# A change to a kernel

A Trainium2 kernel in raw Bass. Each change is traced through the code before it is run; then its result is given, and at the end why.

## The inputs

From the reference program:

~~~python
D_MODEL = 1024
BATCH = 1
SEQ = 128
DEPTH = 2
DEC_BATCH = 1
DEC_SEQ = 256
PAST_LEN = 128
GRID_W = 64
EPS = 1e-6
CONV_CH = 512
CONV_WIDTH = 31
N_Q_HEADS = 8
N_KV_HEADS = 2
Q_PER_KV = N_Q_HEADS // N_KV_HEADS
HEAD_DIM = 128
Q_BLOCK = 128
ROPE_THETA = 10000.0
ATTN_WIDTH = N_Q_HEADS * HEAD_DIM
KV_WIDTH = N_KV_HEADS * HEAD_DIM
IN0_WIDTH = 2 * CONV_CH + ATTN_WIDTH + 2 * KV_WIDTH
OUT0_WIDTH = CONV_CH + ATTN_WIDTH
SPLIT0 = [CONV_CH, 2 * CONV_CH, 2 * CONV_CH + ATTN_WIDTH, 2 * CONV_CH + ATTN_WIDTH + KV_WIDTH]
RET_HEADS = 8
RET_DK = 128
RET_DV = 256
RET_CHUNK = 128
RET_QK_WIDTH = RET_HEADS * RET_DK
RET_V_WIDTH = RET_HEADS * RET_DV
IN1_WIDTH = 2 * RET_QK_WIDTH + 3 * RET_V_WIDTH
SPLIT1 = [RET_QK_WIDTH, 2 * RET_QK_WIDTH, 2 * RET_QK_WIDTH + RET_V_WIDTH, 2 * RET_QK_WIDTH + 2 * RET_V_WIDTH]
N_GROUPS = 4
EXPERTS_PER_GROUP = 4
N_EXPERTS = N_GROUPS * EXPERTS_PER_GROUP
EXPERT_FF = 512
TOP_K = 2
~~~

The reference program's inputs, by name, type and shape:

~~~text
x_prompt: float32 [1, 128, 1024]
x_sample: float32 [1, 256, 1024]
cache_k0: float32 [1, 2, 128, 128]
cache_v0: float32 [1, 2, 128, 128]
state_ret_fwd1: float32 [1, 8, 128, 256]
state_ret_bwd1: float32 [1, 8, 128, 256]
c: float32 [1, 1024]
c_ctx: float32 [1024]
norm_mix_g0: float32 [1024]
mod_w0: float32 [1024, 6144]
mod_b0: float32 [6144]
in_w0: float32 [1024, 2560]
conv_w0: float32 [31, 512]
conv_b0: float32 [512]
conv_norm_g0: float32 [512]
conv_norm_b0: float32 [512]
q_norm_g0: float32 [128]
k_norm_g0: float32 [128]
out_w0: float32 [1536, 1024]
norm_ffn_g0: float32 [1024]
moe_grp_w0: float32 [1024, 4]
moe_grp_b0: float32 [4]
moe_rtr_w0: float32 [4, 1024, 4]
moe_rtr_b0: float32 [4, 4]
moe_w_gate0: float32 [16, 1024, 512]
moe_w_up0: float32 [16, 1024, 512]
moe_w_down0: float32 [16, 512, 1024]
norm_mix_g1: float32 [1024]
mod_w1: float32 [1024, 6144]
mod_b1: float32 [6144]
in_w1: float32 [1024, 8192]
ret_decay_fwd1: float32 [8]
ret_decay_bwd1: float32 [8]
out_w1: float32 [2048, 1024]
norm_ffn_g1: float32 [1024]
moe_grp_w1: float32 [1024, 4]
moe_grp_b1: float32 [4]
moe_rtr_w1: float32 [4, 1024, 4]
moe_rtr_b1: float32 [4, 4]
moe_w_gate1: float32 [16, 1024, 512]
moe_w_up1: float32 [16, 1024, 512]
moe_w_down1: float32 [16, 512, 1024]
final_norm_g: float32 [1024]
~~~

## The kernel

This version passes the check below. Parts that the changes do not touch are left out, as marked.

~~~python
from contextlib import ExitStack
import numpy as np
import concourse.bass as bass
from concourse import mybir
F32 = mybir.dt.float32
I32 = mybir.dt.int32
U32 = mybir.dt.uint32
ALU = mybir.AluOpType
ACT = mybir.ActivationFunctionType
AX = mybir.AxisListType.X
P = 128
D = 1024
KD = D // P
TT = 3
NT = TT * P
# ... lines 16 to 34 left out
PAIRS = NE // 2
FF = 512
CAP = 64
OVC = CAP // 2
OVS = (NT - CAP) // OVC
OVG = 5
MORE = 10
DIRECT = PAIRS - 2
BY_ROWS = (4, 5)
UROWS = 2 * OVC
YROWS = (DIRECT + MORE) * P
# ... lines 46 to 88 left out
    for n in range(3 * TAPS):
        for b in range(3):
            if n == PRE_TAPS * b:
                left[b] = 0
        b = min((b for b in left if left[b] < TAPS), key=lambda b: (b == prior, left[b], b))
        order.append((b, left[b]))
        left[b] += 1
        prior = b
    return order
TAP_ORDER = plan_taps()
STREAM, PLACE = [], []
MOE_SLOTS = ((2, 3, 6, 7, 4, 0, 5, 1), (4, 6, 2, 0, 5, 7, 3, 1))
APART = NSLOT
LANDING = 6 * DIRECT - 2
TERMS, SUMS = 1, 2
HALF = 256
def moe_slots(order):
    n = len(order)
    return [order[(c if c < LANDING + n else c + 1) % n] for c in range(6 * PAIRS - 1)]
def put_moe(layer):
    places = dict(zip(range(1, 6 * PAIRS), moe_slots(MOE_SLOTS[layer])))
    places[0] = APART
    for c in [*range(1, NSLOT + 1), 0, *range(NSLOT + 1, 6 * PAIRS)]:
        STREAM.append(("moe", layer, c))
        PLACE.append(places[c])
def plan_stream():
    def put(kind, layer, chunks, slots):
        for i, c in enumerate(chunks):
            STREAM.append((kind, layer, c))
            PLACE.append(slots[i % len(slots)])
    use = [("mod", 0, c) for c in range(MODS)] + [("in", 0, 0), ("in", 0, 1)]
    for n in range(3 * TT):
        use += [("in", 0, 2 + n // TT)] + MODS_BEHIND[n]
    use += MODS_ATTENTION + [("out", 0, c) for c in (1, 2, 0)]
    first = sorted(set(use), key=use.index)
    done = {key: max(n for n, k in enumerate(use) if k == key) for key in first}
    held = [None] * 5
    for key in first:
        i = min(range(5), key=lambda i: -1 if held[i] is None else done[held[i]])
        held[i] = key
        put(key[0], key[1], [key[2]], [i])
    put_moe(0)
    seen = []
    for kind, step, _ in RET:
        key = ("in", 1, step) if kind == "job" else ("out", 1, step) if kind == "out" else None
        if key and key not in seen:
            seen.append(key)
    for n, (kind, layer, c) in enumerate(seen):
        put(kind, layer, [c], [TERMS if n == len(seen) - 1 else (3, 0)[n % 2]])
    put_moe(1)
plan_stream()
INDEX = {key: i for i, key in enumerate(STREAM)}
USES = [sum(PLACE[j] == PLACE[i] for j in range(i)) for i in range(len(STREAM))]
BEFORE = [max([j for j in range(i) if PLACE[j] == PLACE[i]], default=None) for i in range(len(STREAM))]
JOBS = {}
for _c, _k in ((0, CB), (1, CB), (2, TT), (3, TT), (4, TT)):
    for _t in range(_k):
        JOBS[(0, _c, _t)] = len(JOBS) + 1
for _kind, _s, _t in RET:
    if _kind == "job":
        JOBS[(1, _s, _t)] = len(JOBS) + 1
JOBS0 = 2 * CB + 3 * TT
MOD_COLS = (5, 0)
FIRST_MOD, FIRST_COLS = 6, 0
def mod_bank(g):
    return 6 + g % 2 if g < 4 else 1 + g % 2
FIRST_BANKS = ((1, 2, 3), (7, 4, 5))
GLU_BANK = ((6, 1, 2, 3), (0, 4, 5, 7))
# ... lines 157 to 163 stand in the diff
def turn_bank(s, t, half):
    if s in NORM_BANKS:
        return NORM_BANKS[s][t] + half
    if s == 0:
        return FIRST_BANKS[half][t]
    return SECOND_BANKS[t][half]
def sel_count(l, p):
    return sum(BY_ROWS[:l]) + p + 1
def rows_count(l, p):
    return sum(PAIRS - n for n in BY_ROWS[:l]) + p - BY_ROWS[l] + 1
def rows_buffer(l, p):
    return (p - BY_ROWS[l]) % 2
def rows_landed(l, p):
    pairs = [(m, q) for m in range(l + 1) for q in range(BY_ROWS[m], PAIRS) if m < l or q <= p]
    return 16 * sum(rows_buffer(*pair) == rows_buffer(l, p) for pair in pairs)
def unit_counts(l, p):
    n, d = OVS * (PAIRS * l + p), OVS * (2 * l + max(p - DIRECT, 0))
    return [n * STEPS[0][i] + d * (STEPS[1][i] - STEPS[0][i]) for i in range(3)] + [n - d, (OVS + 1) * (PAIRS * l + p)]
PLAIN = ("q0",)
STEPS1 = [st for kind, st, t in RET if kind == "job" and t == 0 and st not in PLAIN]
PAIR_NO = {st: n for n, st in enumerate(STEPS1)}
def bank_uses(ev):
    kind, st, t = ev
    if kind == "job" and st in PAIR_NO and t:
        return [("prod", st, 0), ("prod", st, 1)] if t == 1 else [("prod", st, 2)]
    return [ev] if kind in ("job", "out") else []
JOB_EVENTS = [e for e in RET if e[0] == "job"]
OUT_EVENTS = [e for e in RET if e[0] == "out"]
SHARED = [use for e in RET for use in bank_uses(e)]
ROPES = [e for e in JOB_EVENTS if e[1][0] in "qk" and e[2] > 0]
UNTIL = {e: n for n, e in enumerate(SHARED)}
COPIED = [e for e in JOB_EVENTS if e[2] == 0 or e[1] in PLAIN or (e[1][0] in "fb" and e[2] == 2)]
COPY_NO = {e: n + 1 for n, e in enumerate(COPIED)}
OUT_NO = {e: n + 1 for n, e in enumerate(OUT_EVENTS)}
ROPE_NO = {e: n + 1 for n, e in enumerate(ROPES)}
ROPED = {e: sum(r in RET[:RET.index(e)] for r in ROPES) for e in OUT_EVENTS}
LAST_JOB = JOBS[(1,) + JOB_EVENTS[-1][1:]]
def backbone_kernel(nc, x_in, cst, par, fgain, cache_k, cache_v, st_in, mod_w, in_w, out_w, w_gate,
                    w_up, w_down, y_out, new_k, new_v, st_out):
    with ExitStack() as ctx:
        def sb(name, shape, dt=F32):
            return ctx.enter_context(nc.sbuf_tensor(name, shape, dt))[:]
        def sem(name):
            return ctx.enter_context(nc.semaphore(name))
        PS = ctx.enter_context(nc.psum_tensor("PS", [P, 8, 512], F32))
        ring = sb("ring", [P, NRING * SLOT])
        x = sb("x", [P, TT, D])
        hT = sb("hT", [P, KD, NT])
        gate_row = sb("gate_row", [P, 2, D])
        C = sb("C", [P, C_ALL])
        V = sb("V", [P, V_ALL])
        cond = sb("cond", [P, KD, 32])
        modc = sb("modc", [P, 2, 48, 2])
        gain = sb("gain", [P, 4, KD, 2])
        stat = sb("stat", [P, 64])
        counts = sb("counts", [P, PAIRS], I32)
        idx = sb("idx", [P, PAIRS], U32)
        idx2 = sb("idx2", [P, 2, TT], U32)
        brow = sb("brow", [P, PAIRS], I32)
        AREA = LOW + 2 * SLOT
        area = sb("area", [P, AREA])
        ident, ones = C[:, C_ID:C_ID + P], C[:, C_ONE:C_ONE + P]
        eps = C[:, C_EPS:C_EPS + 1]
        iota_cap = C[:, C_IOTA:C_IOTA + CAP]
        def slot(i):
            if i < NRING:
                return ring[:, i * SLOT:(i + 1) * SLOT]
            o = LOW + (i - NRING) * SLOT
# ... lines 232 to 245 left out
        yd = nc.dram_tensor("yd", [YROWS + OVS * UROWS, D], F32).ap()
# ... lines 247 to 261 left out
        over = y_ov[:, 0:TT * NE * OVS].rearrange("p (a b) -> p a b", b=OVS)
        more = y_ov[:, 512:512 + PAIRS * OVS].rearrange("p (a b) -> p a b", b=OVS)
# ... lines 264 to 311 left out
        sumsq, rms, xn_ready, xnT_mm, hT_dve, hT_act, x_ready = map(sem, (
            "sumsq", "rms", "xn_ready", "xnT_mm", "hT_dve", "hT_act", "x_ready"))
# ... lines 314 to 324 left out
        sel_ready, idx_mm, idx_ready, h_stored, gath_mm, gath_copied, egate_mm, eup_mm, silu_done, hid_ready = map(sem, (
            "sel_ready", "idx_mm", "idx_ready", "h_stored", "gath_mm", "gath_copied", "egate_mm", "eup_mm", "silu_done",
            "hid_ready"))
# ... lines 328 to 342 left out
        ov_pe, ov_act, ov_dve, ov_key, ov_stored = map(sem, ("ov_pe", "ov_act", "ov_dve", "ov_key", "ov_stored"))
        ov_picks = sem("ov_picks")
# ... lines 345 to 357 left out
        def need(eng, s, value):
            if not isinstance(value, int) or value > 0:
                eng.wait_ge(s, value)
# ... lines 361 to 385 left out
        def _(sp):
# ... lines 387 to 417 left out
            for i, (kind, l, c) in enumerate(STREAM):
# ... lines 419 to 436 left out
                else:
                    if c == 0:
                        sp.wait_ge(x_ready, TT * (2 * l + 1))
                        for half, dst in enumerate((gate_row, G)):
# ... lines 441 to 454 left out
        def _(pe):
# ... lines 456 to 481 left out
            def modulation(l, chunks):
                for c in chunks:
# ... lines 484 to 486 left out
                    if part == 0:
                        need(pe, mod_copied, g if g > 1 else 0)
# ... lines 489 to 579 left out
            for n in range(3 * TT):
# ... lines 581 to 584 left out
                need(pe, qkT_copied, n - 2)
                heads = range(4 * c, 4 * c + 4) if c < 2 else range(QH, HQK)
                for i, hd in enumerate(heads):
# ... lines 588 to 595 left out
            for u in range(TT * QH + 3):
                if u < TT * QH:
                    t, hd = u // QH, u % QH
                    need(pe, exp_done, u - 1)
# ... lines 600 to 605 left out
                if 2 <= u < TT * QH + 2:
                    w = u - 2
                    pe.wait_ge(pr_ready, w + 1)
                    need(pe, prT_copied, w - 1)
# ... lines 610 to 612 left out
                if u >= 3:
# ... lines 614 to 616 left out
                    if w % 4 == 0:
                        need(pe, o_copied, w // 4)
                    tiles = [0] if t == 0 else [1, 2, 3]
                    for i, kt in enumerate(tiles):
# ... lines 621 to 666 left out
            def experts(l):
# ... lines 668 to 730 left out
                    for i in range(4):
                        mm = pe.transpose(PS[:, 4, i * P:(i + 1) * P], hid[:, i * P:(i + 1) * P], ident)
                    return mm
                def down(p):
                    W = [[], []]
                    for part in range(2):
                        w = here(6 * p + 4 + part)
                        for half in range(2):
                            for k in range(2):
                                for e in range(2):
                                    mm = pe.matmul(PS[64 * e:64 * e + 64, 5 + half, :], hidT[:, 2 * part + k, 64 * e:64 * e + 64],
                                                   w[e][k][:, half * 512:half * 512 + 512],
                                                   start=part == 0 and k == 0, stop=part == 1 and k == 1)
                            if part == 1:
                                mm.then_inc(down_mm, 1)
                        if part == 0:
                            mm.then_inc(down_half, 1)
                        W = [W[e] + w[e] for e in range(2)]
                    return W
                def gather(half, pick):
                    for i in range(4):
                        k = 4 * half + i
                        for t in range(TT):
                            mm = pe.matmul(PS[:, 2 + half, i * P:(i + 1) * P], h[:, t, k * P:(k + 1) * P],
                                           pick[:, t, :], start=t == 0, stop=t == TT - 1)
                    return mm
                def turn_picks(pick):
                    for t in range(TT):
                        mm = pe.transpose(PS[:, 7, t * P:(t + 1) * P], pick[:, t, :], ident)
                    return mm
                def scatter(p, n):
                    t, half = BACK[n]
                    return pe.matmul(PS[:, BACK_BANK[p - DIRECT][n], :], selT[:, t, :],
                                     ygate[cnd(t)][:, half * 512:half * 512 + 512], start=True, stop=True)
                def up_few(j, W):
                    for k in range(KD):
                        for half in range(2):
                            for e in range(2):
                                o = 64 * half + OVC * e
                                mm = pe.matmul(PS[o:o + OVC, j, 0:HALF], gT_few[:, k, OVC * e:OVC * e + OVC],
                                               W[e][k][:, half * HALF:half * HALF + HALF], start=k == 0, stop=k == KD - 1)
                    return mm
                def down_few(W):
                    for k in range(4):
                        for half in range(2):
                            for e in range(2):
                                o = 64 * half + OVC * e
                                mm = pe.matmul(PS[o:o + OVC, 5, :], hidT[:, k % 2, 64 * (k // 2) + OVC * e:64 * (k // 2) + OVC * e + OVC],
                                               W[e][k][:, half * 512:half * 512 + 512], start=k == 0, stop=k == 3)
                    return mm
                def unit(p, a, b, c, e, W):
                    pe.wait_ge(ov_picks, e + 1)
                    for k in range(KD):
                        for t in range(TT):
                            mm = pe.matmul(PS[:, 2, k * UROWS:(k + 1) * UROWS], h[:, t, k * P:(k + 1) * P],
                                           sel_ov[:, t, 0:UROWS], start=t == 0, stop=t == TT - 1)
                    mm.then_inc(ov_pe, 1)
                    pe.wait_ge(ov_act, b + 1)
                    if p >= DIRECT:
                        pe.wait_ge(x_added, 6 * (2 * l + p - DIRECT) + 6)
                    up_few(0, W[0:2]).then_inc(ov_pe, 1)
                    up_few(1, W[2:4]).then_inc(ov_pe, 1)
                    if p >= DIRECT:
                        pe.wait_ge(ov_dve, c + 1)
                        turn_picks(sel_ov).then_inc(ov_pe, 1)
                    pe.wait_ge(ov_dve, c + (1 if p < DIRECT else 2))
                    for i in range(2):
                        mm = pe.transpose(PS[:, 4, i * P:(i + 1) * P], hid[:, i * P:(i + 1) * P], ident)
                    mm.then_inc(ov_pe, 1)
                    pe.wait_ge(ov_act, b + 3)
# ... lines 801 to 814 stand in the diff
                    da, db, dc = STEPS[direct]
                    d = 2 * l + p - DIRECT
                    if p == 2:
                        pe.wait_ge(gate_copied, 4 * s + 4)
                    mm, W = up(0, p, gate_half)
                    mm.then_inc(egate_mm, 1)
                    mm, w = up(1, p, up_half)
                    mm.then_inc(eup_mm, 1)
                    W += w
                    next_tokens(p, 0)
                    if direct:
                        need(pe, x_added, 6 * d)
                        need(pe, ov_dve, c)
                        pe.wait_ge(selw_ready, d + 1)
                        turn_picks(sel).then_inc(selT_mm, 1)
                    if p == 0:
                        pe.wait_ge(counts_ready, l + 1)
                    n = pe.value_load(counts[0:1, p:p + 1], min_val=0, max_val=NT)
                    pe.wait_ge(hid_ready, g + 1)
                    hid_turn().then_inc(hidT_mm, 1)
                    next_tokens(p, 1)
                    if BY_ROWS[l] <= p + 3 < PAIRS:
                        token_rows(p + 3)
                    if p == 1:
                        gate_rows(s, (0, 1, 2, 3), [0])
                        pe.wait_ge(gath_copied, 2 * g + 4)
                        gate_rows(s, (0, 1, 2, 3), [1])
                    pe.wait_ge(hidT_copied, g + 1)
                    need(pe, y_copied, 2 * (DIRECT * l + min(p, DIRECT)))
                    need(pe, ov_act, b)
                    W += down(p)
                    if direct:
                        pe.wait_ge(selT_copied, d + 1)
                        if p == DIRECT:
                            pe.wait_ge(gath_copied, 2 * g + 4)
                        for n6 in range(2 * TT):
                            if n6 < 3 or n6 == 4:
                                pe.wait_ge(y_gated, 4 * d + (1, 2, 3, 0, 4)[n6])
                            scatter(p, n6).then_inc(scat_mm, 1)
                    with pe.If(n < CAP + 1):
                        need(pe, ov_pe, a)
                        pe.sem_inc(ov_pe, da * OVS)
                    with pe.Else():
                        if p + 1 < PAIRS:
                            pe.wait_ge(gath_copied, 2 * g + 4)
                        if direct:
                            pe.wait_ge(x_added, 6 * d + 2)
                        else:
                            pe.wait_ge(y_copied, 2 * (DIRECT * l + p) + 2)
                        with pe.Fori(0, OVS // OVG) as v:
                            with pe.If(n > v * (OVG * OVC) + CAP):
                                with pe.Fori(0, OVG) as u:
                                    with pe.If(n > v * (OVG * OVC) + u * OVC + CAP):
                                        unit(p, v * (OVG * da) + u * da + a, v * (OVG * db) + u * db + b,
                                             v * (OVG * dc) + u * dc + c, v * OVG + u + e, W)
                                    with pe.Else():
                                        pe.wait_ge(ov_pe, v * (OVG * da) + u * da + a)
                                        pe.sem_inc(ov_pe, da)
                                    pe.nop()
                            with pe.Else():
                                pe.wait_ge(ov_pe, v * (OVG * da) + a)
                                pe.sem_inc(ov_pe, OVG * da)
                            pe.nop()
                    pe.nop()
                pe.wait_ge(sel_ready, sel_count(l, 0))
                gather(0, sel).then_inc(gath_mm, 1)
                pe.wait_ge(counts_ready, l + 1)
                gather(1, sel).then_inc(gath_mm, 1)
                for p in range(PAIRS):
# ... lines 884 to 908 left out
            for ev in RET:
# ... lines 910 to 934 left out
                elif kind == "job":
                    i = INDEX[("in", 1, a)]
                    arrived(pe, i)
                    if a == "q0":
                        if b == 1:
                            turn_tile(2, 2)
                        elif b == 0:
                            pe.wait_ge(x_ready, 2 * TT)
# ... lines 943 to 956 left out
                elif kind == "turn":
# ... lines 958 to 961 left out
                    for t in range(TT):
                        for j, src in enumerate((qtok, ktok)):
                            need(pe, turn_copied, 6 * a + 2 * t + j - 1 if t else 0)
# ... lines 965 to 967 left out
                elif kind == "A":
# ... lines 969 to 971 left out
                    need(pe, yr_ready, TT * a)
# ... lines 973 to 979 left out
                    for i, t in enumerate((0, 0, 1, 2)):
# ... lines 981 to 984 left out
                elif kind == "B":
# ... lines 986 to 988 left out
                    need(pe, mixT_copied, 2 * sum(e[0] == "C" for e in RET[:RET.index(ev)]))
# ... lines 990 to 1014 left out
        def _(act):
# ... lines 1016 to 1027 left out
            def norm_stats(s, t):
# ... lines 1029 to 1032 left out
                else:
                    act.wait_ge(x_ready, TT * (s - 1) + t + 1)
# ... lines 1035 to 1037 left out
            def last_stats(s):
# ... lines 1039 to 1043 left out
                act.wait_ge(x_ready, TT * s)
# ... lines 1045 to 1083 left out
            act.sem_inc(ov_stored, 16)
# ... lines 1085 to 1099 left out
            for n in range(3 * TT):
# ... lines 1101 to 1116 left out
                for i, hd in enumerate(heads):
# ... lines 1118 to 1142 left out
            for u in range(TT * QH + 3):
                if u < TT * QH:
                    n = P if u < QH else 3 * P
                    act.wait_ge(s_max, u + 1)
                    need(act, prT_mm, u - 2)
# ... lines 1148 to 1172 left out
            def experts(l):
# ... lines 1174 to 1186 left out
                def copy2(dst, bank):
                    for half in range(2):
                        a = act.activation(dst[:, half * 512:half * 512 + 512], PS[:, bank + half, :], ACT.Copy)
# ... lines 1190 to 1196 left out
                def unit(p, a, b, at, stored, n, bound):
                    act.wait_ge(ov_pe, a + 1)
                    act.activation(gT_few.rearrange("p a b -> p (a b)"), PS[:, 2, :], ACT.Copy).then_inc(ov_act, 1)
                    act.wait_ge(ov_pe, a + 2)
                    act.activation(sgate[:, 0:HALF], PS[:, 0, 0:HALF], ACT.Silu).then_inc(ov_act, 1)
                    with act.If(n < bound):
                        act.sem_inc(expert_free[0], 2)
                        act.wait_ge(ov_pe, a + 3)
                        act.sem_inc(expert_free[1], 2)
                    act.wait_ge(ov_pe, a + 4)
                    if p >= DIRECT:
                        act.activation(selT.rearrange("p a b -> p (a b)"), PS[:, 7, 0:NT], ACT.Copy)
                        act.wait_ge(ov_pe, a + 5)
                    act.activation(hidT[:, 0:2, :].rearrange("p a b -> p (a b)"), PS[:, 4, 0:HALF], ACT.Copy).then_inc(ov_act, 1)
                    if p < DIRECT:
                        act.wait_ge(ov_pe, a + 5)
# ... lines 1213 to 1218 left out
                    else:
                        act.wait_ge(ov_pe, a + 6)
                        act.sem_inc(ov_act, 1)
# ... lines 1222 to 1224 left out
                def pair(p):
                    g, direct = base + p, p >= DIRECT
                    a, b, c, o, _ = unit_counts(l, p)
                    da, db, dc = STEPS[direct]
                    d = 2 * l + p - DIRECT
# ... lines 1230 to 1233 left out
                    with act.If(n < CAP + 1):
                        act.wait_ge(gate_half, g + 1)
                        act.sem_inc(expert_free[0], 1)
                        act.wait_ge(egate_mm, g + 1)
                        act.sem_inc(expert_free[0], 1)
                        act.activation(sgate, PS[:, 0, :], ACT.Silu).then_inc(silu_done, 1)
                        act.wait_ge(up_half, g + 1)
                        act.sem_inc(expert_free[1], 1)
                        act.wait_ge(eup_mm, g + 1)
                        act.sem_inc(expert_free[1], 1)
# ... lines 1244 to 1248 left out
                    if direct:
# ... lines 1250 to 1260 left out
                    if direct:
                        act.wait_ge(down_mm, 2 * g + 2)
                    else:
                        need(act, pair_stored, 16 * (DIRECT * l + p))
# ... lines 1265 to 1268 left out
                        act.wait_ge(y_copied, 2 * (DIRECT * l + p) + 2)
# ... lines 1270 to 1274 left out
                    with act.If(n > CAP):
                        unit(p, a, b, at + P, 32 * o + 16, n, CAP + OVC + 1)
                        with act.If(n < CAP + OVC + 1):
                            act.wait_ge(ov_act, b + db)
                            act.sem_inc(ov_act, db * (OVS - 1))
                            if not direct:
                                act.wait_ge(ov_stored, 32 * o + 48)
                                act.sem_inc(ov_stored, 32 * (OVS - 1))
                        with act.Else():
                            with act.Fori(1, OVS) as u:
                                with act.If(n > u * OVC + CAP):
                                    unit(p, u * da + a, u * db + b, at + u * UROWS + P, u * 32 + 32 * o + 16, n,
                                         u * OVC + CAP + OVC + 1)
                                with act.Else():
                                    act.wait_ge(ov_act, u * db + b)
                                    act.sem_inc(ov_act, db)
                                    if not direct:
                                        act.wait_ge(ov_stored, u * 32 + 32 * o + 16)
                                        act.sem_inc(ov_stored, 32)
                                act.nop()
                        act.sem_inc(expert_free[2], 2)
                    with act.Else():
                        need(act, ov_act, b)
                        act.sem_inc(ov_act, db * OVS)
                        if not direct:
                            act.wait_ge(ov_stored, 32 * o + 16)
                            act.sem_inc(ov_stored, 32 * OVS)
# ... lines 1302 to 1312 left out
            def copy_products(a):
                n, part = PAIR_NO[a], int(a[1])
                if a[0] == "q":
                    need(act, mix_ready, 4 * part)
                elif a[0] == "k":
                    need(act, kd_ready, 4 * part)
                elif a[0] == "v":
                    need(act, rB_mm, TT * 2 * (part - 1))
                else:
                    need(act, mix_ready, 2 * (part - 1))
                act.wait_ge(prod_mm, 2 * n + 1)
                need(act, sums_done, 6 * n - 4)
# ... lines 1325 to 1344 left out
            for ev in RET:
# ... lines 1346 to 1352 left out
                elif kind == "job" and ev in COPY_NO:
                    act.wait_ge(proj_mm, JOBS[(1, a, b)])
                    bank, part = UNTIL[ev] % 3, int(a[1])
                    if a == "f1" and b == 0:
                        act.wait_ge(gate_mm, 12)
                    if a[0] == "q":
                        need(act, mix_ready, 4 * part)
# ... lines 1360 to 1362 left out
                    if a[0] in "fb":
                        dst = sg1[part % 2][:, "fb".index(a[0]), :, :]
                        need(act, mix_ready, 2 * (part - 1))
                    if a[0] == "v":
                        need(act, rB_mm, TT * 2 * (part - 1))
                    if a[0] == "k":
                        need(act, kd_ready, 4 * part)
                    act.activation(dst[:, b, :], PS[:, bank, :],
# ... lines 1371 to 1373 left out
                elif kind == "turn":
                    for t in range(TT):
                        for j, dst in enumerate((q1T, k1T)):
# ... lines 1377 to 1379 left out
                elif kind == "A":
                    act.wait_ge(rA_mm, 3 * a + 2)
                    need(act, state_out, 32 * a)
# ... lines 1383 to 1398 left out
                elif kind == "C":
                    o = 2 * (a % 2)
                    if a % 2 == 0:
                        need(act, out_mm, 6 + 6 * (a // 2) if a else 0)
# ... lines 1403 to 1419 left out
        def _(pool):
# ... lines 1421 to 1427 left out
            for j in range(1, TAPS):
                need(pool, pool_chain, 2 * (j - 2) + 1 if j > 2 else 0)
# ... lines 1430 to 1434 left out
            def experts(l):
# ... lines 1436 to 1449 left out
                pool.wait_ge(pair_stored, 16 * DIRECT * (l + 1))
                pool.wait_ge(ov_stored, 32 * OVS * DIRECT * (l + 1) + 16)
                pool.wait_ge(expert_free[2], 2 * (base + DIRECT))
# ... lines 1453 to 1458 left out
            for i in range(MORE):
                pool.dma_start(yd[(DIRECT + i) * P:(DIRECT + i + 1) * P, :], C[:, 0:D]).then_inc(yd_filled, 16)
# ... lines 1461 to 1467 left out
            for a in range(RH):
# ... lines 1469 to 1471 left out
                need(pool, rA_mm, 3 * a)
                for i, (t, d) in enumerate(((0, 0), (0, 1), (1, 0), (2, 1))):
# ... lines 1474 to 1479 left out
        def _(dve):
# ... lines 1481 to 1576 left out
            last = [None] * 3
            def conv_tap(b, j):
# ... lines 1579 to 1582 left out
                else:
                    dve.wait_ge(dve_chain, last[b])
# ... lines 1585 to 1588 left out
                else:
                    last[b] = mark(i)
# ... lines 1591 to 1616 left out
            for n in range(3 * TT):
# ... lines 1618 to 1627 left out
                need(dve, qk_ready, n - 1)
# ... lines 1629 to 1665 left out
            for i in range(6):
# ... lines 1667 to 1673 left out
                if half:
                    i.then_inc(x_ready, 1)
# ... lines 1676 to 1681 left out
            def experts(l):
# ... lines 1683 to 1722 left out
                def weighted(p, pick):
                    o = 2 * (p - DIRECT)
                    pick = pick.rearrange("p t (e c) -> p t e c", e=2)
                    return dve.tensor_tensor(pick, pick, wl[:, :, o:o + 2].unsqueeze(3).to_broadcast([P, TT, 2, CAP]), ALU.mult)
                def weighted_few(p):
                    o = 2 * (p - DIRECT)
                    few = [sel_ov[:, :, 64 * i:64 * i + UROWS].rearrange("p t (e c) -> p t e c", e=2) for i in range(2)]
                    for i in (1, 0):
                        j = dve.tensor_tensor(few[i], few[0], wl[:, :, o:o + 2].unsqueeze(3).to_broadcast([P, TT, 2, OVC]),
                                              ALU.mult)
                    return j
                def more_picks(p, count, step):
                    keys = key[:, :, 2 * p:2 * p + 2]
                    dve.tensor_scalar(keys, keys, -float(step), None, ALU.add).then_inc(ov_key, 1)
                    dve.wait_ge(ov_key, count)
                    dve.tensor_tensor(sel_ov[:, :, 0:UROWS].rearrange("p t (e c) -> p t e c", e=2),
                                      keys.unsqueeze(3).to_broadcast([P, TT, 2, OVC]),
                                      iota_cap[:, 0:OVC].unsqueeze(1).unsqueeze(1).to_broadcast([P, TT, 2, OVC]),
                                      ALU.is_equal).then_inc(ov_picks, 1)
# ... lines 1742 to 1748 left out
                for i, hot in enumerate((o1, o2)):
# ... lines 1750 to 1753 left out
                steps = C[:, C_STEP:C_STEP + OVS]
                key48 = key.rearrange("p a b -> p (a b)")
                link(dve.tensor_tensor(more, cntf.unsqueeze(2).to_broadcast([P, PAIRS, OVS]),
                                       steps.unsqueeze(1).to_broadcast([P, PAIRS, OVS]), ALU.is_gt))
# ... lines 1758 to 1765 left out
                link(dve.tensor_tensor(over, key48.unsqueeze(2).to_broadcast([P, TT * NE, OVS]),
                                       steps.unsqueeze(1).to_broadcast([P, TT * NE, OVS]), ALU.is_gt))
                land = C[:, C_LAND:C_LAND + 2 * OVS].rearrange("p (e u) -> p e u", e=2)
                over2 = over.rearrange("p (a e) u -> p a e u", e=2)
                link(dve.tensor_tensor(over2, over2, land.unsqueeze(1).to_broadcast([P, TT * PAIRS, 2, OVS]), ALU.mult))
# ... lines 1771 to 1778 left out
                kept = 2 * DIRECT
# ... lines 1780 to 1784 left out
                    link(dve.tensor_tensor(wl2 if c else wl, em[:, :, kept:NE],
                                           rs[:, 8 + c, :].unsqueeze(2).to_broadcast([P, TT, 4]), ALU.mult))
                    link(dve.tensor_tensor(em, em, ke, ALU.mult))
                    link(dve.tensor_reduce(row[:, c, :], em[:, :, 0:kept], AX, ALU.add))
                link(dve.tensor_tensor(wl, wl, wl2, ALU.add))
                dve.tensor_copy(idx2, row).then_inc(rows_ready, 1)
                def back_to_x(t):
                    dve.wait_ge(y1_scaled, TT * l + t + 1)
                    dve.wait_ge(y2_back[t], 16 * (l + 1))
                    link(dve.scalar_tensor_tensor(y1[l][t], y2[l][t], there[:, 1, t:t + 1], y1[l][t], ALU.mult, ALU.add))
                    link(dve.tensor_tensor(y1[l][t], y1[l][t], gate_row[:, cnd(t), :], ALU.mult))
                    dve.tensor_tensor(x[:, t, :], x[:, t, :], y1[l][t], ALU.add).then_inc(combined, 1)
                    dve.wait_ge(combined, TT * l + t + 1)
                def gated():
                    for half in range(2):
                        for c in range(2):
                            yield half, c, dve.tensor_tensor(ygate[c][:, half * 512:half * 512 + 512], PS[:, 5 + half, :],
                                                             gate_row[:, c, half * 512:half * 512 + 512], ALU.mult)
                def add(p, n):
                    t, half = BACK[n]
                    c = slice(half * 512, half * 512 + 512)
                    return dve.tensor_tensor(x[:, t, c], x[:, t, c], PS[:, BACK_BANK[p - DIRECT][n], :], ALU.add)
                def pair(p):
                    g, direct, last = base + p, p >= DIRECT, p == PAIRS - 1
                    a, b, c, _, e = unit_counts(l, p)
                    d = 2 * l + p - DIRECT
                    da, db, dc = STEPS[direct]
                    n = dve.value_load(counts[0:1, p:p + 1], min_val=0, max_val=NT)
                    if BY_ROWS[l] <= p + 3 < PAIRS:
                        picks(p + 3, sel_ov).then_inc(early_ready, 1)
                    if p + 1 <= DIRECT:
                        dve.wait_ge(gath_mm, 2 * g + 2)
                        if p + 1 < BY_ROWS[l]:
                            picks(p + 1, sel).then_inc(sel_ready, 1)
                        elif p + 1 == DIRECT:
                            link(picks(p + 1, sel))
                            weighted(p + 1, sel).then_inc(selw_ready, 1)
                    elif last:
                        dve.wait_ge(selT_mm, d)
                        link(picks(p, sel))
                        weighted(p, sel).then_inc(selw_ready, 1)
                        for t in range(2):
                            back_to_x(t)
                    if p == 1:
                        dve.wait_ge(expert_free[0], 2 * base + 1)
                        gate_diag(s)
                    dve.wait_ge(silu_done, g + 1)
                    dve.wait_ge(eup_mm, g + 1)
                    dve.tensor_tensor(hid, sgate, PS[:, 1, :], ALU.mult).then_inc(hid_ready, 1)
                    if last:
                        back_to_x(2)
                    if BY_ROWS[l] <= p + 3 < PAIRS:
                        token_rows(p + 3)
                    if p == DIRECT:
                        dve.wait_ge(gate_copied, 4 * s + 4)
                        dve.wait_ge(pair_stored, 16 * DIRECT * (l + 1))
                        dve.wait_ge(ov_stored, 32 * OVS * DIRECT * (l + 1) + 16)
                    if direct:
                        dve.wait_ge(down_mm, 2 * g + 1)
                        for half, k, i in gated():
                            i.then_inc(y_gated, 1)
                            if half == 0 and k == 1:
                                dve.wait_ge(down_mm, 2 * g + 2)
                    def unit(a, b, c):
                        if direct:
                            dve.wait_ge(ov_pe, a + 1)
                            weighted_few(p).then_inc(ov_dve, 1)
                        dve.wait_ge(ov_act, b + 2)
                        dve.wait_ge(ov_pe, a + 3)
# ... lines 1854 to 1871 stand in the diff
                        if direct:
                            for n6 in range(2 * TT):
                                dve.wait_ge(scat_mm, 6 * d + n6 + 1)
# ... lines 1875 to 1891 stand in the diff
                                    dve.sem_inc(ov_dve, dc)
                                    dve.wait_ge(ov_picks, u + e + 1)
# ... lines 1894 to 1907 stand in the diff
                                add(p, n6).then_inc(x_added, 1)
# ... lines 1909 to 1920 stand in the diff
                for p in range(PAIRS):
                    pair(p)
            experts(0)
            norm(2)
            dve.wait_ge(hT_dve, 2 * TT + 4)
            dve.wait_ge(hT_act, 2 * TT + 4)
            a11, a12 = hT[:, 0:4, cols(1)], hT[:, 4:8, cols(1)]
            a21, a22 = hT[:, 0:4, cols(2)], hT[:, 4:8, cols(2)]
            dve.tensor_tensor(hsum[:, 0], a21, a22, ALU.add).then_inc(hsum_ready, 1)
            dve.tensor_tensor(hsum[:, 1], a11, a21, ALU.subtract).then_inc(hsum_ready, 1)
            dve.wait_ge(hsum_ready, 1)
            dve.tensor_tensor(hsum[:, 2], hsum[:, 0], a11, ALU.subtract).then_inc(hsum_ready, 1)
            dve.wait_ge(hsum_ready, 3)
            dve.tensor_tensor(hsum[:, 3], a12, hsum[:, 2], ALU.subtract).then_inc(hsum_ready, 1)
            gate_diag(2)
            dve.wait_ge(dec_ready, 1)
            dve.tensor_scalar(dec[:, 4, :], dec[:, 4, :], -1.0, None, ALU.mult).then_inc(dec_ready, 1)
            dve.wait_ge(dec_ready, 3)
            def roped(ev):
                _, a, b = ev
                src = (qtok if a[0] == "q" else ktok)[:, b, :].rearrange("p (a b) -> p a b", a=4)
                need(dve, rope_done, ROPE_NO[ev] - 1)
                rope(rtmp[:, 0, :].rearrange("p (a b) -> p a b", a=4), rtmp[:, 1, :].rearrange("p (a b) -> p a b", a=4),
                     src, 4, C[:, C_COS + P * (b - 1):C_COS + P * b],
                     C[:, C_SIN + P * (b - 1):C_SIN + P * b]).then_inc(rope_done, 1)
            def pair_sums(a, b):
                m = PAIR_NO[a]
                if b == 0:
                    i = INDEX[("in", 1, a)]
                    w = wslot(i)
                    arrived(dve, i)
                    if m:
                        dve.wait_ge(proj_mm, JOBS[(1, STEPS1[m - 1], 2)])
                    low, high = w[:, 0:4, :], w[:, 4:8, :]
                    for j, (u, v) in enumerate(((low[:, :, HALF:], low[:, :, 0:HALF]), (high[:, :, HALF:], low[:, :, HALF:]),
                                                (high[:, :, HALF:], term[:, 0]), (high[:, :, 0:HALF], term[:, 2]))):
                        if j > 1:
                            dve.wait_ge(term_ready, 4 * m + (1, 3)[j - 2])
                        dve.tensor_tensor(term[:, j], u, v, ALU.subtract).then_inc(term_ready, 1)
                    return
                dst = target(a)
                middle, last = dst[:, 512 + HALF:1024 + HALF], dst[:, 1024 + HALF:1536]
                if b == 1:
                    dve.wait_ge(prod_copied, 2 * m + 1)
                    dve.tensor_tensor(dst[:, 512:512 + HALF], products[:, 0:HALF], products[:, HALF:],
                                      ALU.add).then_inc(sums_done, 1)
                    return
                second, third = (PS[:, UNTIL[("prod", a, i)] % 3, :] for i in (1, 2))
                dve.wait_ge(prod_copied, 2 * m + 2)
                dve.tensor_tensor(last, last, products[:, 0:HALF], ALU.add).then_inc(sums_done, 1)
                dve.wait_ge(prod_mm, 2 * m + 2)
                dve.wait_ge(sums_done, 6 * m + 2)
                dve.tensor_tensor(middle.rearrange("p (a b) -> p a b", a=2), last.unsqueeze(1).to_broadcast([P, 2, HALF]),
                                  second.rearrange("p (a b) -> p a b", a=2), ALU.add).then_inc(sums_done, 1)
                dve.wait_ge(proj_mm, JOBS[(1, a, 2)])
                dve.wait_ge(sums_done, 6 * m + 3)
                dve.tensor_tensor(last, last, third[:, 0:HALF], ALU.add).then_inc(sums_done, 1)
                dve.tensor_tensor(middle, middle, third, ALU.add).then_inc(sums_done, 1)
                dve.wait_ge(sums_done, 6 * m + 4)
                dve.tensor_tensor(last, last, third[:, HALF:], ALU.add).then_inc(sums_done, 1)
            ahead = {0: ("job", "f1", 1), 1: ("job", "b1", 2), 2: ("job", "v2", 1), 3: ("job", "b2", 1), 4: ("A", 5, 0),
                     5: ("A", 6, 0), 6: ("out", 2, 0)}
            order = list(RET)
            for a, ev in ahead.items():
                order.remove(("C", a, 0))
                order.insert(order.index(ev), ("C", a, 0))
            for ev in order:
                kind, a, b = ev
# ... lines 1989 to 1997 left out
                elif kind == "out":
# ... lines 1999 to 2003 left out
                    need(dve, rope_done, ROPED[ev])
# ... lines 2005 to 2008 left out
                    if a == 3 and half:
                        i.then_inc(x_ready, 1)
                        dve.wait_ge(x_ready, 6 + t + 1)
# ... lines 2012 to 2020 left out
                elif kind == "A":
                    dve.wait_ge(rA_mm, 3 * a + 1)
                    dve.wait_ge(mask_ready, a + 1)
                    need(dve, yr_sq, a)
# ... lines 2025 to 2034 left out
                elif kind == "B":
                    need(dve, mix_ready, a)
# ... lines 2037 to 2049 left out
                elif kind == "C":
                    dve.wait_ge(yr_rms, a + 1)
                    link(dve.reciprocal(stat[:, 30:36], stat[:, 24:30]))
                    need(dve, mixT_mm, 2 * a)
# ... lines 2054 to 2064 left out
def shape_constants():
# ... lines 2066 to 2102 left out
    c[:, C_STEP:C_STEP + OVS] = CAP + np.arange(OVS) * OVC
    c[:, C_LAND:C_LAND + 2 * OVS] = OVC
# ... lines 2105 to 2132 left out
        return nc.dram_tensor(name, shape, _mybir.dt.from_np(_np.dtype("float32")), kind="ExternalOutput").ap()
# ... lines 2134 to 2161 left out
~~~

## The check

Each version is built for the chip and then run in the instruction-level simulator with its race detector on. The run must end, and the outputs must be finite and agree with the reference within bounds. A version can fail by a data race, a semaphore race, a deadlock, NaN or inf, wrong values, a read of memory that it has not written, or a refusal by the build. The simulator fills memory that was never written with NaN and refuses most reads of bytes that still belong to an earlier tile.

## Change 1, to the kernel above

~~~diff
--- before.py
+++ after.py
@@ -157,7 +157,7 @@
 SECOND_BANKS = ((5, 6), (3, 4), (7, 5))
 BACK = ((0, 0), (1, 0), (0, 1), (2, 0), (1, 1), (2, 1))
 BACK_BANK = ((2, 3, 4, 7, 5, 6), (2, 3, 4, 7, 0, 1))
-FEW_BACK = ((1, 2), (2, 6), (0, 4))
+FEW_BACK = ((0, 6), (1, 2), (2, 0))
 STEPS = ((5, 4, 1), (9, 4, 5))
 NORM_BANKS = {1: (6, 0, 2), 3: (6, 4, 2)}
 BACK_TO_H = {1: (4, 6, 0), 3: (0, 4, 6)}
@@ -801,14 +801,12 @@
                     down_few(W[4:6]).then_inc(ov_pe, 1)
                     if p >= DIRECT:
                         for t, bank in FEW_BACK:
-                            pe.wait_ge(ov_dve, c + (3 if t else 4))
+                            pe.wait_ge(ov_dve, c + (4 if t else 3))
                             for half in range(2):
                                 q = slice(64 * half, 64 * half + UROWS)
                                 mm = pe.matmul(PS[:, bank + half, :], selT[q, t, :], ygate[cnd(t)][q, 0:512],
                                                start=True, stop=True)
-                            if t:
-                                mm.then_inc(ov_pe, 1)
-                        mm.then_inc(ov_pe, 1)
+                            mm.then_inc(ov_pe, 1)
                 def pair(p):
                     g, direct = base + p, p >= DIRECT
                     a, b, c, _, e = unit_counts(l, p)
@@ -1854,18 +1852,25 @@
                         dve.tensor_tensor(hid[:, 0:HALF], sgate[:, 0:HALF], PS[:, 1, 0:HALF], ALU.mult).then_inc(ov_dve, 1)
                         if direct:
                             dve.wait_ge(ov_pe, a + 6)
-                            for k in (1, 0):
+                            for k in (0, 1):
                                 for half in range(2):
                                     q = slice(64 * half, 64 * half + UROWS)
                                     i = dve.tensor_tensor(ygate[k][q, 0:512], PS[q, 5, :],
                                                           gate_row[q, k, half * 512:half * 512 + 512], ALU.mult)
                                 i.then_inc(ov_dve, 1)
-                            for n3, (t, bank) in enumerate(FEW_BACK):
-                                dve.wait_ge(ov_pe, a + 7 + n3)
-                                i = dve.tensor_tensor(x[:, t, :], x[:, t, :],
-                                                      PS[:, bank:bank + 2, :].rearrange("p a b -> p (a b)"), ALU.add)
+                    def few_back(a, c, done):
+                        for n3, (t, bank) in enumerate(FEW_BACK):
+                            dve.wait_ge(ov_pe, a + 7 + n3)
+                            i = dve.tensor_tensor(x[:, t, :], x[:, t, :],
+                                                  PS[:, bank:bank + 2, :].rearrange("p a b -> p (a b)"), ALU.add)
+                            if done:
+                                i.then_inc(x_ready, 1)
+                        if done:
+                            dve.wait_ge(x_ready, TT * (2 * l + 2))
+                            dve.sem_inc(ov_dve, 1)
+                        else:
                             i.then_inc(ov_dve, 1)
-                            dve.wait_ge(ov_dve, c + 5)
+                        dve.wait_ge(ov_dve, c + 5)
                     with dve.If(n > CAP):
                         need(dve, ov_pe, a)
                         more_picks(p, e + 1, CAP)
@@ -1875,17 +1880,24 @@
                                 add(p, n6).then_inc(x_added, 1)
                             dve.wait_ge(x_added, 6 * d + 6)
                         unit(a, b, c)
-                        more_picks(p, e + 2, OVC)
                         with dve.If(n < CAP + OVC + 1):
-                            dve.wait_ge(ov_dve, c + dc)
+                            if direct:
+                                few_back(a, c, last)
+                            else:
+                                dve.wait_ge(ov_dve, c + dc)
                             dve.sem_inc(ov_dve, dc * (OVS - 1))
-                            dve.wait_ge(ov_picks, e + 2)
-                            dve.sem_inc(ov_picks, OVS - 1)
-                            dve.sem_inc(ov_key, OVS - 1)
+                            dve.wait_ge(ov_picks, e + 1)
+                            dve.sem_inc(ov_picks, OVS)
+                            dve.sem_inc(ov_key, OVS)
                         with dve.Else():
+                            if direct:
+                                few_back(a, c, False)
+                            more_picks(p, e + 2, OVC)
                             with dve.Fori(1, OVS) as u:
                                 with dve.If(n > u * OVC + CAP):
                                     unit(u * da + a, u * db + b, u * dc + c)
+                                    if direct:
+                                        few_back(u * da + a, u * dc + c, False)
                                     more_picks(p, u + e + 2, OVC)
                                 with dve.Else():
                                     dve.wait_ge(ov_dve, u * dc + c)
@@ -1894,14 +1906,20 @@
                                     dve.sem_inc(ov_picks, 1)
                                     dve.sem_inc(ov_key, 1)
                                 dve.nop()
+                            if last:
+                                dve.sem_inc(x_ready, TT)
                         dve.nop()
-                        if last:
-                            dve.sem_inc(x_ready, TT)
                     with dve.Else():
                         dve.wait_ge(down_half, g + 1)
                         dve.sem_inc(expert_free[2], 1)
                         dve.wait_ge(down_mm, 2 * g + 2)
                         dve.sem_inc(expert_free[2], 1)
+                        need(dve, ov_dve, c)
+                        dve.sem_inc(ov_dve, dc * OVS)
+                        need(dve, ov_picks, e)
+                        dve.sem_inc(ov_picks, OVS + 1)
+                        need(dve, ov_key, e)
+                        dve.sem_inc(ov_key, OVS + 1)
                         if direct:
                             for n6 in range(2 * TT):
                                 dve.wait_ge(scat_mm, 6 * d + n6 + 1)
@@ -1909,12 +1927,6 @@
                                 if last and BACK[n6][1]:
                                     dve.wait_ge(x_added, 6 * d + n6 + 1)
                                     dve.sem_inc(x_ready, 1)
-                        need(dve, ov_dve, c)
-                        dve.sem_inc(ov_dve, dc * OVS)
-                        need(dve, ov_picks, e)
-                        dve.sem_inc(ov_picks, OVS + 1)
-                        need(dve, ov_key, e)
-                        dve.sem_inc(ov_key, OVS + 1)
                     if direct and not last:
                         dve.wait_ge(x_added, 6 * d + 6)
                     dve.nop()
~~~

### Trace

1. Hunks in order.
 - FEW_BACK: tile 0 now uses banks 6,7, tile 1 banks 2,3, tile 2 banks 0,1. Before: tile 1 on 2,3, tile 2 on 6,7, tile 0 on 4,5.
 - PE unit: the ov_dve wait becomes c+3 for tile 0 and c+4 for the others, and every tile increments ov_pe.
 - DVE unit: ygate is built for k=0, then k=1. The adds into x move to few_back, which may increment x_ready per tile.
 - DVE slow branch: more_picks moves into the Else. The single-unit path bumps ov_picks and ov_key by OVS. x_ready comes from few_back(last), or from a sem_inc in the Else.
 - DVE fast branch: the ov_dve, ov_picks and ov_key bumps move ahead of the adds.

2. PE count in a direct unit: gather 1, up_few 2 and 3, turn_picks 4, hid transpose 5, down_few 6, three tiles 7, 8, 9. STEPS[1][0] is 9. few_back waits on a+7+n3, so a+7, a+8, a+9 stand for tiles 0, 1, 2. The counts agree.

3. DVE count: weighted_few c+1, hid product c+2, ygate[0] c+3, ygate[1] c+4, few_back c+5; dc is 5. Tile 0 waits for c+3, which is ygate[0]. Tiles 1 and 2 wait for c+4. The old code paired k=0 with t=0 in the same way through c+4, so cnd(0)=0 fits. With done, the three adds give x_ready and `dve.sem_inc(ov_dve, 1)` gives the fifth. That comes after the wait on a+9, which PE reaches only after c+4, so no increment overtakes.

4. Picks counts, OVS = (384-64)/32 = 10. Single unit: one from more_picks(e+1), then 10, total 11. Multi unit: e+1, e+2, then nine trips u=1..9, total 11. Fast: 11. unit_counts uses OVS+1 = 11. ov_key moves likewise, and more_picks has waited for its own key increment. The dropped second more_picks of the single path fed no unit.

5. x_ready. Single path on the last pair: three increments in the order of tiles 0, 1, 2, which is the order in which `act.wait_ge(x_ready, TT * (s - 1) + t + 1)` reads them. The DVE wait is TT*(2l+2): 6 for l=0, 12 for l=1. In the multi path few_back(False) ends by waiting for c+5, so all adds of the last executed trip are done before `dve.sem_inc(x_ready, TT)`. In the fast path the old per-tile increments remain. All sum to TT.

6. Do the early x_ready values let PE write a bank still being added from? For s=2, SECOND_BANKS gives tile 0 banks 5,6, tile 1 banks 3,4 and tile 2 banks 7,5. After tile 0's add, 6,7 are free; after tile 1's, 2,3 are. The product q0 b=0 waits for x_ready 2*TT = 6. If it uses a low bank, all adds are complete. The printed part is consistent; the elided norm lines cannot be checked.

7. Fast-branch reorder: ov_dve now reaches the next pair's c before the adds. In pair 7 PE first has `need(pe, x_added, 6 * d)`, so turn_picks still waits for the adds of pair 6. This closes.

8. Banks inside one unit. Banks 6,7 for tile 0: bank 7 was read by ACT's selT copy. ACT is strict FIFO, and PE waited for b+3 from the later hidT copy before down_few, as in the old use by tile 2. Bank 6 was read by the pair's gated products, whose scatters and adds finished before the unit (x_added 6d+6). While DVE still builds ygate[1] from bank 5, PE writes 6,7: different banks. Banks 0,1 for tile 2: ACT's Silu of bank 0 precedes b+3, and DVE's read of bank 1 is c+2, on which PE waited. The unit itself is clean.

9. Who writes banks 0,1 after tile 2's matmuls, while DVE adds them? Within the Fori, the next unit starts with `pe.wait_ge(ov_picks, e + 1)`, and that pick is issued after few_back's wait on c+5. Ordered.

10. What of the last unit of pair 6, going to pair 7? Say n=80, so one unit. PE issues tile 2 into banks 0 and 1 with the increment to a+9. The remaining trips only wait on and bump ov_pe. Then pair(7): p is not 2, so the first printed work is `mm, W = up(0, p, gate_half)`, then `up(1, p, up_half)`. Their products are read as `PS[:, 0, :]` by ACT and `PS[:, 1, :]` by DVE, so they write banks 0 and 1. `need(pe, ov_dve, c)`, the wait that covers few_back's c+5, stands after both, with next_tokens between. Meanwhile DVE waits for a+9 and reads banks 0,1 over 1024 columns into x[:,2,:].

11. Could the weights order it? DIRECT=6, so pair 7 starts at chunk 42, placed by index 41, order[41%8]=order[1]. The previous holder is index 33, chunk 34, a down chunk of pair 5. It is released long before, so chunk 42 can be resident. Chunk 43 needs chunk 36's slot, released by ACT at a+2, also before few_back. Neither release depends on few_back. The gathered tokens of pair 7 were already awaited by `pe.wait_ge(gath_copied, 2 * g + 4)` before the units. None of these waits orders the DVE read.

12. Before the change no few bank was 0 or 1, so the late ov_dve wait was enough: banks 4 and 5 are next touched by hid_turn and down, both behind it. BACK_BANK says the same: pair 6 uses (2,3,4,7,5,6), and only pair 7 uses 0 and 1. The body of up is left out. A wait on ov_dve there would close this, but nothing printed shows one, and the old banks did not need it. The Trainium skill's PSUM page says that a TensorE write and a VectorE read of one bank and quadrant at once are a collision; the write could also destroy the sum.

13. Is the path run? It needs an expert in pair 6 of either layer with more than 64 of 384 tokens, against a mean of 48. The counts are not printed. Pair 7 has no following up in its layer, so an overflow only there stays clean.

14. Weighing. All counts balance and the x_ready order holds. The one open access is tile 2 in banks 0,1 after pair 6's last unit, overwritten by pair 7's gate matmuls ahead of `need(pe, ov_dve, c)`. A data race is forecast if pair 6 overflows; if it never does, the run would pass.

Verdict before the run: it fails with a data race (chance of passing: 42 in 100).

### Result

The version failed with a data race.

~~~text
PsumBankConflict: PSUM bank conflict (core 0): PE WRITE(PS) and the earlier DVE READ(PS) both use PSUM bank 0, partitions 0-31, and nothing orders them: the earlier instruction is DVE instruction #426 and engine PE is only synchronized with DVE instructions through #423.
Prior Instruction I-12423 : DVE TensorTensor wait:S[ov_pe]>=309 out=[dt.float32@x_set+2048:[[3072, 128], [1, 1024]]] in=[dt.float32@x_set+2048:[[3072, 128], [1, 1024]], dt.float32@PS_set:[[4096, 128], [1, 1024]]] op=AluOpType.add  update:S[ov_dve]++1
Current Instruction I-3325 :  PE Matmult wait:S[gath_copied]>=15 out=[dt.float32@PS_set:[[4096, 64], [1, 512]]] in=[dt.float32@ring_set+12288:[[24576, 128], [1, 512]], dt.float32@hT_set:[[3072, 128], [1, 64]]] start_tensor_calc=True stop_tensor_calc=False tile_size=(128, 64) tile_position=(0, 0) 
~~~

## Trying a fix

Step 10 found it. DVE #426, waiting for `ov_pe` 309 (a=300, plus 9), is layer 0 pair 6's tile 2 add. The PE write to bank 0, waiting for `gath_copied` 15 (2*7+1), is pair 7's gate matmul. It needs `ov_dve` 110 first.

~~~diff
--- before.py
+++ after.py
@@ -815,4 +815,6 @@
                     if p == 2:
                         pe.wait_ge(gate_copied, 4 * s + 4)
+                    if p > DIRECT:
+                        need(pe, ov_dve, c)
                     mm, W = up(0, p, gate_half)
                     mm.then_inc(egate_mm, 1)
~~~

Pair 7's c is 110 in layer 0, which DVE reaches only after `few_back`, so `up` writes banks 0 and 1 after the add. DVE needs nothing from PE's pair 7 to get there, so no cycle arises, and no count changes. Pair 6's fast branch reads neither bank. The remaining risk is a second fault at the handover to the left-out norm lines. Chance of passing: 83 in 100.

The patched version passed the check.

The run confirms that `need(pe, ov_dve, c)` ahead of pair 7's `up` orders tile 2's add before the matmuls, without a deadlock; the patched version was not run on a chip. The patch cures the fault and keeps the whole change. It gives up any overlap of pair 7's gate and up matmuls with pair 6's last `few_back`. Pair 7's later `ov_dve` wait is now redundant.

## Why change 1 failed

The rule comes from the message and the code: an access must be ordered before another engine touches the same bank and partition quadrant. Before the change tile 0 used banks 4 and 5, next written by `hid_turn` and `down`, both behind `need(pe, ov_dve, c)`. The change puts tile 2 on banks 0 and 1, which pair 7's `up` writes ahead of that wait. A chip could be harmed too: the Trainium skill's PSUM page says that such a write and read at the same time raise `PSUM_COLLISION`, and that the colliding reads mostly get wrong data. Nothing stopped the matmul from overwriting tile 2's result before it was read either.

The trace in hindsight. Step 10 decided it, finding the pair 7 gate matmuls ahead of `need(pe, ov_dve, c)`; step 11 shut out the weight and token waits as possible protection, and step 12 told why the late wait had been enough for the old banks.

The result settles step 13's doubt: pair 6 of layer 0 does overflow. The printed add is its first unit, and with PE going straight to pair 7 the count likely lies in 65 to 96. It also settles step 12's doubt about the left-out body of `up`: no wait there covers the read. Step 6 stays open on its left-out norm lines, though the patched version keeps that `x_ready` order and passes. Step 9's ordering inside the loop holds, as `more_picks` follows `few_back`.

To carry over. When a result is moved to another PSUM bank, find the next access to the new bank by another engine, in the following iteration too, and check that its wait on the reader stands before that access. A wait placed for the old bank may come too late.
